# A change to a kernel

A Trainium2 kernel in Tile for eight cores. Each change is traced through the code before it is run; then its result is given, and at the end why.

## The inputs

From the reference program:

~~~python
D_MODEL = 1024
BATCH = 1
SEQ = 1024
DEPTH = 2
N_POOL_LAYERS = DEPTH // 2
N_ATTN_LAYERS = DEPTH - N_POOL_LAYERS
POOL_WINDOWS = (2, 4, 8, 16)
N_POOL_GROUPS = len(POOL_WINDOWS)
POOL_GROUP_WIDTH = D_MODEL // N_POOL_GROUPS
HEAD_DIM = 64
N_HEADS = D_MODEL // HEAD_DIM
Q_BLOCK = 128
ATTN_SCALE = HEAD_DIM ** -0.5
NEG_BIG = -1e30
N_GROUPS = 4
EXPERTS_PER_GROUP = 4
N_EXPERTS = N_GROUPS * EXPERTS_PER_GROUP
TOP_K = 2
D_EXPERT = D_MODEL // 4
EPS = 1e-6
kernel_name = "yoco_pool_fox_hmoe_trunk"
_drawn_inputs = setup_float32
def setup_float32(seed: int = 0) -> dict:
    key = jax.random.key(0)
    ks = jax.random.split(key, 21)
    f32 = jnp.float32
    D = D_MODEL
    HD_ALL = N_HEADS * HEAD_DIM
    GW = POOL_GROUP_WIDTH
    def nrm(k, shape, fan_in):
        return jax.random.normal(k, shape, f32) * fan_in ** -0.5
    def gain(k, shape):
        return 1.0 + 0.02 * jax.random.normal(k, shape, f32)
    return {
        "x": jax.random.normal(ks[0], (BATCH, SEQ, D), f32),
        "mix_norm": gain(ks[1], (DEPTH, D)),
        "ffn_norm": gain(ks[2], (DEPTH, D)),
        "pool_w": nrm(ks[3], (N_POOL_LAYERS, N_POOL_GROUPS, GW, GW), GW),
        "pool_scale": 0.5 + 0.05 * jax.random.normal(ks[4], (N_POOL_LAYERS, D), f32),
        "kv_norm": gain(ks[5], (D,)),
        "w_k": nrm(ks[6], (D, HD_ALL), D),
        "w_v": nrm(ks[7], (D, HD_ALL), D),
        "w_f": nrm(ks[8], (D, N_HEADS), D),
        "b_f": 2.0 + 0.5 * jax.random.normal(ks[9], (N_HEADS,), f32),
        "w_q": nrm(ks[10], (N_ATTN_LAYERS, D, HD_ALL), D),
        "w_o": nrm(ks[11], (N_ATTN_LAYERS, HD_ALL, D), HD_ALL),
        "router_g": nrm(ks[12], (DEPTH, D, N_GROUPS), D),
        "router_g_b": 0.01 * jax.random.normal(ks[13], (DEPTH, N_GROUPS), f32),
        "router_e": nrm(ks[14], (DEPTH, D, N_EXPERTS), D),
        "router_e_b": 0.01 * jax.random.normal(ks[15], (DEPTH, N_EXPERTS), f32),
        "w_gate": nrm(ks[16], (DEPTH, N_EXPERTS, D, D_EXPERT), D),
        "w_up": nrm(ks[17], (DEPTH, N_EXPERTS, D, D_EXPERT), D),
        "w_down": nrm(ks[18], (DEPTH, N_EXPERTS, D_EXPERT, D), D_EXPERT),
        "final_norm": gain(ks[19], (D,)),
    }
def setup_float32(seed=0):
    import zlib
    import numpy as np
    out = dict(_drawn_inputs(seed))
    spreads = {}
    factors = {'kv_norm': 3.462, 'router_g_b': 4.47, 'router_e_b': 3.584, 'final_norm': 2.836}
    for name, (base, spread) in spreads.items():
        noise = np.random.default_rng([zlib.crc32(name.encode()), seed]).standard_normal(out[name].shape)
        drawn = base * np.exp(spread * noise) if base else spread * noise
        out[name] = __import__('jax').numpy.asarray(drawn.astype(out[name].dtype))
    for name, factor in factors.items():
        out[name] = (out[name] * factor).astype(out[name].dtype)
    return out
def setup_inputs():
    return {k: jnp.asarray(v).astype(jnp.bfloat16) for k, v in setup_float32(0).items()}
~~~

## The kernel

This version passes the check below. Parts that the changes do not touch are left out, as marked.

~~~python
import numpy as np
import ml_dtypes
from concourse import mybir
import concourse.bass as bass
BF = mybir.dt.bfloat16
F32 = mybir.dt.float32
A = mybir.AluOpType
ACTF = mybir.ActivationFunctionType
AX = mybir.AxisListType
G = [list(range(8))]
EPS = 1e-6
CAP = 32
NEG = -1e30
def input_shard_spec():
    return {}
def _consts():
    p = np.arange(128)
    ident = np.eye(128)
    tri_strict = (p[:, None] < p[None, :]).astype(np.float32)
    tri_incl = (p[:, None] <= p[None, :]).astype(np.float32)
    mask_qk = np.where(p[None, :] > p[:, None], NEG, 0.0)
    mask_kq = np.where(p[:, None] > p[None, :], NEG, 0.0)
# ... lines 23 to 27 left out
    cb = np.concatenate([ident, tri_strict, mask_qk, mask_kq, np.ones((128, 128)), blk.reshape(128, 256)], axis=1)
# ... lines 29 to 43 left out
def kernel(tc, ins, outs):
# ... lines 45 to 52 left out
    with tc.sbuf_pool(name="cst", bufs=1) as cst, tc.sbuf_pool(name="wk", bufs=1) as wk, \
            tc.sbuf_pool(name="wp", bufs=2) as wp, \
            tc.psum_pool(name="psb", bufs=2) as psb, tc.psum_pool(name="psm", bufs=4) as psm:
        def sb(shape, dt, name, tag=None):
            return wk.tile(shape, dt, name=name, tag=tag or name)
        def mid(dt=F32, shape=None):
            return psm.tile(shape or ([128, 512] if dt == F32 else [128, 1024]), dt, name="mid", tag="mid")
        def big():
            return psb.tile([128, 1024], F32, name="big", tag="big")
# ... lines 62 to 67 left out
        bnd = cst.tile([128, 4, 128], BF, name="bnd")
        bndh = cst.tile([16, 4, 128], BF, name="bndh")
        nc.sync.dma_start(out=bnd[:], in_=band_d[bass.ds(pid * 128, 128), :].rearrange("p (g t) -> p g t", g=4))
        nc.sync.dma_start(out=bndh[:], in_=bandh_d[bass.ds(pid * 16, 16), :].rearrange("p (g t) -> p g t", g=4))
        cb = cst.tile([128, 7, 128], BF, name="cb")
        gr = cst.tile([40, 128], BF, name="gr")
# ... lines 74 to 76 left out
        nc.scalar.dma_start(out=cb[:], in_=cb_d[:, :].rearrange("p (a b) -> p a b", a=7))
        ident, tri_s, mqk, mkq, onesb = (cb[:, i] for i in range(5))
        pw = cst.tile([128, 4, 2, 256], BF, name="pw")
        nc.sync.dma_start(out=pw[:], in_=ins["pool_w"][0].rearrange("g (k p) d -> p g k d", p=128))
        psc = cst.tile([128, 1024], BF, name="psc", tag="psc")
        nc.sync.dma_start(out=psc[:], in_=ins["pool_scale"][0:1, :].broadcast_to([128, 1024]))
        cf = cst.tile([128, 640], F32, name="cf")
        nc.sync.dma_start(out=cf[:], in_=cf_d[:, :])
        tri_f, ones_f, ident_f = cf[:, 0:128], cf[:, 128:256], cf[:, 512:640]
        iota = cf[:, 256:512].rearrange("p (s r q) -> p s r q", s=2, r=8)
        rw = cst.tile([128, 2, 8, 20], BF, name="rw")
        rbias = cst.tile([128, 2, 20], BF, name="rbias")
        def load_router(l):
            nc.sync.dma_start(out=rw[:, l, :, 0:4], in_=ins["router_g"][l].rearrange("(k p) e -> p k e", p=128))
            nc.sync.dma_start(out=rw[:, l, :, 4:20], in_=ins["router_e"][l].rearrange("(k p) e -> p k e", p=128))
            nc.sync.dma_start(out=rbias[:, l, 0:4], in_=ins["router_g_b"][l:l + 1, :].broadcast_to([128, 4]))
            nc.sync.dma_start(out=rbias[:, l, 4:20], in_=ins["router_e_b"][l:l + 1, :].broadcast_to([128, 16]))
        load_router(0)
        def load_experts(l, gate=None):
            t = {}
            for j in range(2):
                g = wk.tile([128, 8, 256], BF, name="eg", tag=f"eg{j}")
                u = wk.tile([128, 8, 256], BF, name="eu", tag=f"eu{j}")
                d = wk.tile([128, 2, 1024], BF, name="ed", tag=f"ed{j}")
                eid = bass.ds(eids[j], 1)
                if gate is not None:
                    for t_ in (g, u, d):
                        nc.vector.tensor_copy(t_[0:1, 0, 0:1], gate)
                nc.sync.dma_start(out=g[:], in_=ins["w_gate"][l, eid].rearrange("e (k p) f -> p (e k) f", p=128))
                nc.sync.dma_start(out=u[:], in_=ins["w_up"][l, eid].rearrange("e (k p) f -> p (e k) f", p=128))
                nc.sync.dma_start(out=d[:], in_=ins["w_down"][l, eid].rearrange("e (k p) f -> p (e k) f", p=128))
                t[j] = (g, u, d)
            return t
        eids = [nc.sync.snap(pid * 2), nc.sync.snap(pid * 2 + 1)]
        gB = cst.tile([128, 1024], BF, name="gB0", tag="gB")
        nc.sync.dma_start(out=gB[:], in_=ins["ffn_norm"][0:1, :].broadcast_to([128, 1024]))
        experts0 = load_experts(0)
        wf = cst.tile([128, 8, 16], BF, name="wf")
        nc.sync.dma_start(out=wf[:], in_=ins["w_f"].rearrange("(k p) e -> p k e", p=128))
        fbias = cst.tile([1, 16], BF, name="fbias")
        nc.sync.dma_start(out=fbias[:], in_=ins["b_f"].rearrange("(o e) -> o e", o=1))
        load_router(1)
        def gated(tile, ap, chunks, gate):
            c0, n = chunks[0], len(chunks)
            nc.vector.tensor_copy(tile[0:1].rearrange("p (c t) f -> p c t f", t=2)[:, c0:c0 + n, 0, 0:1], gate.unsqueeze(1).broadcast_to([1, n, 1]))
            for c in chunks:
                nc.sync.dma_start(out=tile[:, 2 * c:2 * c + 2], in_=ap[256 * c:256 * c + 256].rearrange("(k p) f -> p k f", p=128))
        wkk = wk.tile([128, 8, 1024], BF, name="sqk", tag="sqk")
        wqq = wk.tile([128, 8, 1024], BF, name="sqq", tag="sqq")
        wvv = wk.tile([128, 8, 1024], BF, name="sqv", tag="sqv")
        xin = [[sb([128, 8, 8, CAP], BF, f"xin{l}{j}") for j in range(2)] for l in range(2)]
        yin = [[sb([128, 2, 1024], BF, f"yin{l}{j}") for j in range(2)] for l in range(2)]
        Kt = [sb([128, 8, 128], BF, f"Kt{e}") for e in range(2)]
        Qt = [sb([128, 8, 128], BF, f"Qt{e}") for e in range(2)]
        va = sb([128, 8, 2, 66], BF, "va")
        lin = sb([128, 8, 2], F32, "lin")
        axi = sb([128, 8, 4], F32, "axi")
        oin = sb([128, 8, 128], BF, "oin")
        fin = sb([128, 8, 1024], BF, "fin")
        shared = [t[:] for l in range(2) for t in xin[l] + yin[l]] + [t[:] for t in Kt + Qt] + [va[:], lin[:], axi[:], oin[:], fin[:]]
        wz = cst.tile([128, 512], BF, name="wz")
        nc.vector.memset(wz[:], 0.0)
        wps = mid()
        for _ in range(14):
            nc.tensor.matmul(wps[:], lhsT=wz[:, 0:128], rhs=wz[:], start=True, stop=True)
        def warm(n, after):
            with tc.issue_after(after.ins):
                ps = mid()
                for _ in range(n):
                    nc.tensor.matmul(ps[:], lhsT=wz[:, 0:128], rhs=wz[:], start=True, stop=True)
        mhalf = cst.tile([128, 1], F32, name="mhalf")
        nc.gpsimd.memset(mhalf[:], -0.5)
        def sumsq(src, ss, parts=128):
            junk = sb([128, 1024], BF, "junk")
            nc.scalar.activation(junk[0:parts, 0:512], src[:, 0:512], ACTF.Square, scale=1.0 / 32, accum_out=ss[:, 0:1])
            nc.vector.tensor_tensor_reduce(out=junk[0:parts, 512:1024], in0=src[:, 512:1024], in1=src[:, 512:1024],
                                           scale=1.0 / 1024, scalar=EPS, op0=A.mult, op1=A.add, accum_out=ss[:, 1:2])
        def rsqrt(inv, ss, parts):
            nc.vector.tensor_tensor(out=ss[:, 0:1], in0=ss[:, 0:1], in1=ss[:, 1:2], op=A.add)
            nc.gpsimd.tensor_tensor(out=inv[:], in0=ss[:, 0:1], in1=mhalf[0:parts], op=A.pow)
        def rms_inv(src, name):
            ss = sb([128, 2], F32, name + "ss")
            sumsq(src, ss)
            inv = sb([128, 1], F32, name + "inv")
            rsqrt(inv, ss, 128)
            return inv
        gps = mid(BF)
        nc.tensor.transpose(gps[:, 0:40], gr[:], ident[0:40, 0:40])
        gc = cst.tile([128, 5, 8], F32, name="gc")
        nc.vector.tensor_copy(gc[:].rearrange("p a b -> p (a b)"), gps[:, 0:40])
        rwg0 = cst.tile([128, 8, 20], F32, name="rwg0")
        nc.gpsimd.tensor_tensor(out=rwg0[:], in0=rw[:, 0], in1=gc[:, 2, :].unsqueeze(2).broadcast_to([128, 8, 20]), op=A.mult)
        rwg1 = cst.tile([128, 8, 20], BF, name="rwg1")
        nc.gpsimd.tensor_tensor(out=rwg1[:], in0=rw[:, 1], in1=gc[:, 3, :].unsqueeze(2).broadcast_to([128, 8, 20]), op=A.mult)
        cctx = tc.collective(replica_groups=G, shared_outs=shared, sems=17)
        cc = cctx.__enter__()
        nsem = [0]
        def a2a(o, i, pat="R p S f -> S p R f", repeat=False, sizes=None):
            s = cc.sems[nsem[0]]
            nsem[0] += 1
            kw = {"repeat": pat} if repeat else {"rearrange": pat}
            inc = cc.remote_dma_broadcast_einops(o, i, remote_sem=s, sizes=sizes, **kw)
            cc.wait_inc(s, inc, acquire=[o])
        fl3 = lambda t: t[:].rearrange("p a b -> p (a b)")
# ... lines 181 to 209 left out
        for s in range(2):
# ... lines 211 to 216 left out
            nc.vector.tensor_tensor(out=h[:, sl], in0=h[:, sl], in1=xs[:, sl], op=A.add)
        def transposes(hn):
            tp = mid(BF)
            for k in range(8):
                nc.tensor.transpose(tp[:, k * 128:(k + 1) * 128], hn[:, k * 128:(k + 1) * 128], ident)
            return tp
        def moe(l, experts, gB, gate1=None, gate2=None, gate3=None):
# ... lines 224 to 260 left out
            P = sb([128, 2, 2, 8, 16], BF, "P")
# ... lines 262 to 275 left out
            den = sb([128, 1], F32, "den")
# ... lines 277 to 279 left out
            for j in range(2):
                xsrc = sb([128, 8, 8, CAP], BF, f"xsrc{j}")
                for kp in range(4):
# ... lines 283 to 288 left out
                    for s_ in range(2):
# ... lines 290 to 292 left out
                        else:
                            nc.vector.tensor_copy(dst, src[:, :, :, s_])
                a2a(xin[l][j][:].rearrange("p r k s -> p r (k s)"), xsrc[:].rearrange("p r k s -> p r (k s)"))
            warm(10, last)
            gps2 = mid(BF)
            gr_ = gat[:].rearrange("p (r j) -> p r j", j=2)
            for j in range(2):
                Pg = sb([128, 2, 8, 16], BF, f"Pg{j}")
                nc.gpsimd.tensor_tensor(out=Pg[:], in0=P[:, j], in1=gr_[:, :, j].unsqueeze(1).unsqueeze(3).broadcast_to([128, 2, 8, 16]), op=A.mult)
                for s in range(2):
                    nc.tensor.transpose(gps2[:, (2 * j + s) * 128:(2 * j + s + 1) * 128], Pg[:, s].rearrange("p r q -> p (r q)"), ident)
            GT = sb([128, 4, 128], BF, "GT")
            nc.vector.tensor_copy(GT[:].rearrange("p a b -> p (a b)"), gps2[:, 0:512])
            if gate1:
                gate1(xsrc[0:1, 7, 7, 31:32])
            for j in range(2):
                wg, wu, wd = experts[j]
                x_ = xin[l][j]
                hh = sb([128, 2, 2, 8, 16], BF, f"hh{j}")
                for f in range(2):
                    gu = big()
                    gp, up = gu[:, 0:512], gu[:, 512:1024]
                    for k in range(8):
                        nc.tensor.matmul(gp[:, 0:256], lhsT=wg[:, k, f * 128:(f + 1) * 128], rhs=x_[:, :, k, :], start=k == 0, stop=k == 7)
                    for k in range(8):
                        nc.tensor.matmul(up[:, 0:256], lhsT=wu[:, k, f * 128:(f + 1) * 128], rhs=x_[:, :, k, :], start=k == 0, stop=k == 7)
                    sil = wp.tile([128, 256], F32, name="sil", tag="sil")
                    nc.scalar.activation(sil[:], gp[:, 0:256], ACTF.Silu)
                    v4 = lambda t: t.rearrange("p (r s q) -> p r s q", r=8, s=2)
                    nc.vector.tensor_tensor(out=hh[:, f].rearrange("p s r q -> p r s q"), in0=v4(up[:, 0:256]), in1=v4(sil[:]), op=A.mult)
                ysrc = sb([128, 2, 1024], BF, "ysrc", f"xsrc{j}")
                for s in range(2):
                    yp = [mid(), mid()]
                    for f in range(2):
                        lh = hh[:, f, s].rearrange("p r q -> p (r q)")
                        for n in range(2):
                            last = nc.tensor.matmul(yp[n][:], lhsT=lh, rhs=wd[:, f, 512 * n:512 * n + 512], start=f == 0, stop=f == 1)
                    nc.scalar.activation(ysrc[:, s, 0:512], yp[0][:], ACTF.Copy)
                    nc.vector.tensor_copy(ysrc[:, s, 512:1024], yp[1][:])
                gate = gate2 if j == 0 else gate3
                if gate:
                    gate(ysrc[0:1, 1, 1023:1024])
                a2a(yin[l][j][:].rearrange("p s d -> p (s d)"), ysrc[:].rearrange("p s d -> p (s d)"), pat="R (S a) d -> S (R a) d", sizes={"a": 16})
            warm(10, last)
            cp = big()
            for j in range(2):
                for s in range(2):
                    for n in range(2):
                        nc.tensor.matmul(cp[:, 512 * n:512 * n + 512], lhsT=GT[:, 2 * j + s], rhs=yin[l][j][:, s, 512 * n:512 * n + 512],
                                         start=(j == 0 and s == 0), stop=(j == 1 and s == 1))
            for n in range(2):
                sl = slice(512 * n, 512 * n + 512)
                nc.vector.tensor_tensor(out=h[:, sl], in0=cp[:, sl], in1=h[:, sl], op=A.add)
            overflow(l, hn, sel, posx, gat)
        def overflow(l, hn, sel, posx, gat):
# ... lines 348 to 351 left out
            cmx = sb([1, 1], mybir.dt.int32, "cmx")
            nc.vector.tensor_reduce(out=cmx[:], in_=nps[0:1, 0:16], axis=AX.X, op=A.max)
            over = nc.values_load(cmx[0:1, 0:1], min_val=0, max_val=128)
            with tc.If(over > CAP):
                go = sb([128, 16], F32, "go")
                nc.vector.scalar_tensor_tensor(out=go[:], in0=posx[:], scalar=CAP + 0.5, in1=gat[:], op0=A.is_gt, op1=A.mult)
                tp = transposes(hn)
                hTg = sb([128, 8, 128], BF, "hTg", "hT")
                nc.vector.tensor_copy(fl3(hTg), tp[:])
                for e in range(16):
                    ce = nc.values_load(cnt[0:1, e:e + 1], min_val=0, max_val=128)
                    with tc.If(ce > CAP):
                        op = big()
                        for f in range(2):
                            g = sb([128, 8, 128], BF, "fbg", "pT0")
                            u = sb([128, 8, 128], BF, "fbu", "pT1")
                            d = sb([128, 1024], BF, "fbd", "pT2")
                            fs = slice(128 * f, 128 * f + 128)
                            nc.sync.dma_start(out=g[:], in_=ins["w_gate"][l, e, :, fs].rearrange("(k p) f -> p k f", p=128))
                            nc.sync.dma_start(out=u[:], in_=ins["w_up"][l, e, :, fs].rearrange("(k p) f -> p k f", p=128))
                            nc.sync.dma_start(out=d[:], in_=ins["w_down"][l, e, fs, :])
                            gp = mid()
                            for i, w in enumerate((g, u)):
                                for k in range(8):
                                    nc.tensor.matmul(gp[:, 128 * i:128 * i + 128], lhsT=w[:, k], rhs=hTg[:, k], start=k == 0, stop=k == 7)
                            sil = wp.tile([128, 256], F32, name="sil", tag="sil")
                            nc.scalar.activation(sil[:, 0:128], gp[:, 0:128], ACTF.Silu)
                            ho = sb([128, 128], BF, "ho", "ho")
                            nc.vector.tensor_tensor(out=ho[:], in0=gp[:, 128:256], in1=sil[:, 0:128], op=A.mult)
                            for n in range(2):
                                nc.tensor.matmul(op[:, 512 * n:512 * n + 512], lhsT=ho[:], rhs=d[:, 512 * n:512 * n + 512], start=f == 0, stop=f == 1)
                        for n in range(2):
                            sl = slice(512 * n, 512 * n + 512)
                            nc.vector.scalar_tensor_tensor(out=h[:, sl], in0=op[:, sl], scalar=go[:, e:e + 1], in1=h[:, sl], op0=A.mult, op1=A.add)
        fk = sb([128, 8, 128], BF, "fk")
        fq = sb([128, 8, 128], BF, "fq")
        nc.gpsimd.memset(fk[:], 0.0)
        nc.gpsimd.memset(fq[:], 0.0)
        for b0 in (0, 64):
            nc.gpsimd.memset(fk[:, :, b0 + 3:b0 + 5], 1.0)
            nc.gpsimd.memset(fq[:, :, b0:b0 + 3], 1.0)
        vones = cst.tile([128, 8, 2, 2], BF, name="vones")
        nc.gpsimd.memset(vones[:], 1.0)
        def gate1(g):
            gated(wkk, ins["w_k"], (0, 1, 2, 3), g)
        def gate2(g):
            gated(wqq, ins["w_q"][0], (0, 1, 2), g)
        def gate3(g):
            gated(wqq, ins["w_q"][0], (3,), g)
            gated(wvv, ins["w_v"], (0, 1, 2, 3), g)
        moe(0, experts0, gB, gate1, gate2, gate3)
        inva = rms_inv(h, "a1")
        hn1 = sb([128, 1024], BF, "hn")
        nc.scalar.activation(hn1[:, 0:512], h[:, 0:512], ACTF.Copy, scale=inva[:])
        nc.vector.tensor_scalar(out=hn1[:, 512:1024], in0=h[:, 512:1024], scalar1=inva[:], scalar2=None, op0=A.mult)
        hTk = sb([128, 8, 128], BF, "hTk", "hT")
        hTq = sb([128, 8, 128], BF, "hTq")
        tps = []
        for half in range(2):
            tp = mid(BF)
            for kk in range(4):
                k = 4 * half + kk
                nc.tensor.transpose(tp[:, kk * 128:(kk + 1) * 128], hn1[:, k * 128:(k + 1) * 128], ident)
            tps.append(tp)
        def gained(dst, half, vec):
            hk = slice(4 * half, 4 * half + 4)
            nc.vector.tensor_tensor(out=dst[:, hk], in0=tps[half][:, 0:512].rearrange("p (a b) -> p a b", a=4),
                                    in1=gc[:, vec, hk].unsqueeze(2).broadcast_to([128, 4, 128]), op=A.mult)
        gained(hTk, 0, 4)
        for k in range(4, 8):
# ... lines 422 to 426 left out
        for k in range(8):
            nc.tensor.matmul(fps[:, 0:16], lhsT=hTk[:, k], rhs=wf[:, k], start=False, stop=k == 7)
        lf = sb([128, 8, 2], F32, "lf")
        fpr = fps[:, 0:16].rearrange("p (s e) -> p s e", e=2)
        for e in range(2):
            nc.scalar.activation(lf[:, :, 1 - e], fpr[:, :, e], ACTF.Softplus, scale=-1.0)
        a2a(lin[:], lf[:])
        def projT(wt, src, dst, scale):
            for hf in range(2):
                pp = mid()
                for s in range(4):
                    for k in range(8):
                        nc.tensor.matmul(pp[:, s * 128:(s + 1) * 128], lhsT=wt[:, k, (4 * hf + s) * 128:(4 * hf + s + 1) * 128], rhs=src[:, k], start=k == 0, stop=k == 7)
                nc.scalar.activation(dst[:, 4 * hf:4 * hf + 4].rearrange("p a b -> p (a b)"), pp[:], ACTF.Copy, scale=scale)
        flat = fl3
        hd = [slice(64, 128), slice(0, 64)]
        ag = [slice(0, 64), slice(64, 128)]
        ksrc = sb([128, 8, 128], BF, "ksrc")
        projT(wkk, hTk, ksrc, 1.0)
        for e in range(2):
            a2a(Kt[e][hd[e]], ksrc[hd[e]])
        qsrc = sb([128, 8, 128], BF, "qsrc")
        projT(wqq, hTq, qsrc, 0.125)
        for e in range(2):
            a2a(Qt[e][hd[e]], qsrc[hd[e]])
        sq2 = sb([128, 8, 128], BF, "sq2", "pT0")
        qk = sb([128, 8, 128], BF, "qk", "pT1")
        for hf in range(2):
            sl = slice(512 * hf, 512 * hf + 512)
            nc.vector.tensor_tensor(out=flat(sq2)[:, sl], in0=flat(qsrc)[:, sl], in1=flat(qsrc)[:, sl], op=A.mult)
            nc.vector.tensor_tensor(out=flat(qk)[:, sl], in0=flat(qsrc)[:, sl], in1=flat(ksrc)[:, sl], op=A.mult)
        vsrc = sb([128, 8, 2, 66], BF, "vsrc")
        nc.gpsimd.memset(vsrc[:, :, :, 64:66], 1.0)
        vps = [mid(), mid()]
        e01 = cb[:, 5:7, 0]
        axs = sb([128, 8, 4], F32, "axs")
        for n in range(2):
            for k in range(8):
                last = nc.tensor.matmul(vps[n][:], lhsT=hTk[:, k], rhs=wvv[:, k, 512 * n:512 * n + 512], start=k == 0, stop=k == 7)
            if n == 0:
                qp = mid()
                for b in range(8):
                    nc.tensor.matmul(qp[:, 4 * b:4 * b + 2], lhsT=sq2[:, b], rhs=e01, start=True, stop=True)
                    nc.tensor.matmul(qp[:, 4 * b + 2:4 * b + 4], lhsT=qk[:, b], rhs=e01, start=True, stop=True)
                nc.vector.tensor_copy(axs[:].rearrange("p a b -> p (a b)"), qp[:, 0:32])
                a2a(axi[:], axs[:])
            nc.scalar.activation(vsrc[:, 4 * n:4 * n + 4, :, 0:64], vps[n][:].rearrange("p (a e d) -> p a e d", a=4, e=2), ACTF.Copy)
        a2a(va[:].rearrange("p r e d -> p r (e d)"), vsrc[:].rearrange("p r e d -> p r (e d)"))
        woo = wk.tile([128, 8, 1024], BF, name="woo", tag="sqq")
        gated(woo, ins["w_o"][0], (0, 1, 2, 3), vsrc[0:1, 7, 1, 0:1])
        experts1 = load_experts(1, vsrc[0:1, 7, 1, 0:1])
        gB1 = cst.tile([128, 1024], BF, name="gB1", tag="gB")
        nc.sync.dma_start(out=gB1[:], in_=ins["ffn_norm"][1:2, :].broadcast_to([128, 1024]))
        fgb = cst.tile([128, 1024], BF, name="fgb", tag="psc")
        nc.sync.dma_start(out=fgb[:], in_=ins["final_norm"].rearrange("(o e) -> o e", o=1).broadcast_to([128, 1024]))
        pre = [sb([128, 8, 2], F32, f"pre{i}") for i in range(2)]
        nc.vector.memset(pre[0][:, 0], 0.0)
        nc.vector.tensor_copy(pre[0][:, 1:8], lin[:, 0:7])
        for i, d in enumerate((1, 2, 4)):
            p0, p1 = pre[i % 2], pre[1 - i % 2]
            nc.vector.tensor_copy(p1[:, 0:d], p0[:, 0:d])
            nc.vector.tensor_tensor(out=p1[:, d:8], in0=p0[:, d:8], in1=p0[:, 0:8 - d], op=A.add)
        Fp = mid()
        nc.tensor.matmul(Fp[:, 0:16], lhsT=tri_f, rhs=lin[:].rearrange("p a b -> p (a b)"), start=True, stop=False)
        nc.tensor.matmul(Fp[:, 0:16], lhsT=ones_f, rhs=pre[1][:].rearrange("p a b -> p (a b)"), start=False, stop=True)
        Fv = Fp[:, 0:16].rearrange("p (r e) -> p r e", e=2)
        Fr = sb([128, 8, 2], F32, "Fr")
# ... lines 494 to 496 left out
        for i in range(3):
            dst = fk[:].rearrange("p r (e c) -> p r e c", e=2)[:, :, :, i]
            nc.vector.tensor_copy(dst, prev[:])
            if i < 2:
                nc.vector.tensor_tensor(out=Fr[:], in0=prev[:], in1=dst, op=A.subtract)
                prev = Fr
        def aug_rows(src, dsts):
            for e in range(2):
                ps = mid(BF)
                for b in range(8):
                    nc.tensor.transpose(ps[:, b * 128:(b + 1) * 128], src[:, b], ident)
                if e == 0:
                    nc.vector.tensor_copy(flat(dsts[e])[ag[e]], ps[ag[e]])
                else:
                    nc.scalar.activation(flat(dsts[e])[ag[e]], ps[ag[e]], ACTF.Copy)
        def set_shift(val):
            v = fq[:].rearrange("p r (e c) -> p r e c", e=2)
            nc.vector.tensor_copy(v[:, :, :, 3], val)
            nc.vector.tensor_tensor(out=v[:, :, :, 4], in0=val, in1=v[:, :, :, 3], op=A.subtract)
            aug_rows(fq, Qt)
        aug_rows(fk, Kt)
        sqj = sb([128, 8, 128], BF, "sqj", "junk")
        nc.scalar.activation(flat(sqj)[hd[0]], flat(Kt[0])[hd[0]], ACTF.Square)
        nc.vector.tensor_tensor(out=flat(sqj)[hd[1]], in0=flat(Kt[1])[hd[1]], in1=flat(Kt[1])[hd[1]], op=A.mult)
        km = sb([128, 2], F32, "km")
        for e in range(2):
            kp = big()
            for n in range(2):
                last = nc.tensor.matmul(kp[:, 512 * n:512 * n + 512], lhsT=cb[:, 5 + e], rhs=flat(sqj)[:, 512 * n:512 * n + 512], start=True, stop=True)
            nc.vector.tensor_reduce(out=km[:, e:e + 1], in_=kp[:], axis=AX.X, op=A.max)
        warm(8, last)
        bnd2 = sb([128, 8, 2], F32, "bnd2")
        nc.vector.scalar_tensor_tensor(out=bnd2[:], in0=axi[:, :, 0:2], scalar=1.03,
                                       in1=km[:].unsqueeze(1).broadcast_to([128, 8, 2]), op0=A.mult, op1=A.mult)
        bm = sb([128, 8, 2], F32, "bm")
        sqrt = nc.scalar.activation(bm[:], bnd2[:], ACTF.Sqrt)
        ex1 = sb([1, 1], F32, "ex1")
        with tc.issue_after(sqrt.ins):
            nc.scalar.activation(ex1[:], mhalf[0:1], ACTF.Exp)
        sh = sb([128, 8, 2], F32, "sh")
        nc.vector.scalar_tensor_tensor(out=sh[:], in0=Fn[:], scalar=-1.0, in1=bm[:], op0=A.mult, op1=A.subtract)
        set_shift(sh[:])
        bad = sb([128, 8, 2], F32, "bad")
        nc.vector.tensor_tensor(out=bad[:], in0=bm[:], in1=axi[:, :, 2:4], op=A.subtract)
        badb = sb([128, 16], BF, "badb")
        nc.vector.tensor_scalar(out=badb[:], in0=bad[:].rearrange("p a b -> p (a b)"), scalar1=70.0, scalar2=None, op0=A.is_gt)
        bps = mid()
        nc.tensor.matmul(bps[:, 0:16], lhsT=onesb, rhs=badb[:], start=True, stop=True)
        bflag = sb([1, 1], mybir.dt.int32, "bflag")
        nc.vector.tensor_reduce(out=bflag[:], in_=bps[0:1, 0:16], axis=AX.X, op=A.max)
        unsafe = nc.values_load(bflag[0:1, 0:1], min_val=0, max_val=128)
        with tc.If(unsafe > 0):
# ... lines 549 to 552 left out
            for b in range(8):
                for e in range(2):
                    sp = big()
                    nk = (b + 1) * 128
                    for n0 in range(0, nk, 512):
                        n1 = min(nk, n0 + 512)
                        last = n1 == nk
                        nc.tensor.matmul(sp[:, n0:n1], lhsT=Qt[e][:, b], rhs=flat(Kt[e])[:, n0:n1], start=True, stop=not last)
                        if last:
                            nc.tensor.matmul(sp[:, nk - 128:nk], lhsT=ident, rhs=mqk, start=False, stop=True)
                    nc.vector.tensor_reduce(out=mneg[:, b, e:e + 1], in_=sp[:, 0:nk], axis=AX.X, op=A.max, negate=True)
            set_shift(mneg[:])
        osrc = sb([128, 8, 128], BF, "osrc", "ksrc")
        npt = [0]
        for c in (1, 0):
            for e in range(2):
                K, Q = Kt[e], Qt[e]
                op = mid()
                opv = op[:, 0:264].rearrange("p (q d) -> p q d", q=4)
                first = True
                for j0 in range(0, 4 * c + 4, 2):
                    sp = big()
                    pT = sb([128, 1024], BF, "pT", f"pT{npt[0] % 4}")
                    npt[0] += 1
                    lay = []
                    for j in (j0, j0 + 1):
                        q0 = max(0, j - 4 * c)
                        w = 512 - 128 * q0
                        if j == j0:
                            base = 0
                        else:
                            base = lay[0][3] if lay[0][3] + w <= 512 else 512
                        lay.append((j, q0, base, w))
                        o = sp[:, base:base + w]
                        diag = j >= 4 * c
                        nc.tensor.matmul(o, lhsT=K[:, j], rhs=flat(Q)[:, 512 * c + 128 * q0:512 * c + 512], start=True, stop=not diag)
                        if diag:
                            nc.tensor.matmul(sp[:, base:base + 128], lhsT=ident, rhs=mkq, start=False, stop=True)
                    tot = lay[1][2] + lay[1][3]
                    nc.scalar.activation(pT[:, 0:tot], sp[:, 0:tot], ACTF.Exp)
                    for j, q0, base, w in lay:
                        for q in range(q0, 4):
                            last = nc.tensor.matmul(opv[:, q, 0:65], lhsT=pT[:, base + 128 * (q - q0):base + 128 * (q - q0) + 128], rhs=va[:, j, 1 - e, 0:65],
                                             start=first, stop=(j == 4 * c + q), skip_group_check=True)
                            first = False
                rec = sb([128, 4], F32, f"rec{c}{e}")
                nc.vector.reciprocal(rec[:], opv[:, :, 64])
                nc.vector.tensor_tensor(out=osrc[:, 4 * c:4 * c + 4, hd[e]], in0=opv[:, :, 0:64], in1=rec[:].unsqueeze(2).broadcast_to([128, 4, 64]), op=A.mult)
        a2a(oin[:], osrc[:])
        warm(10, last)
        oT = sb([128, 8, 128], BF, "oT", "hT")
        otp = [mid(BF), mid(BF)]
        for k in range(8):
            nc.tensor.transpose(otp[k // 4][:, (k % 4) * 128:(k % 4 + 1) * 128], oin[:, k], ident)
        nc.scalar.activation(fl3(oT)[:, 0:512], otp[0][:, 0:512], ACTF.Copy)
        nc.vector.tensor_copy(fl3(oT)[:, 512:1024], otp[1][:, 0:512])
        wop = big()
        for n in range(2):
            for k in range(8):
                nc.tensor.matmul(wop[:, 512 * n:512 * n + 512], lhsT=oT[:, k], rhs=woo[:, k, 512 * n:512 * n + 512], start=k == 0, stop=k == 7)
            sl = slice(512 * n, 512 * n + 512)
            nc.vector.tensor_tensor(out=h[:, sl], in0=wop[:, sl], in1=h[:, sl], op=A.add)
        moe(1, experts1, gB1)
        invf = rms_inv(h, "fin")
        fo = sb([128, 1024], BF, "fo", "hn")
        nc.vector.scalar_tensor_tensor(out=fo[:], in0=h[:], scalar=invf[:], in1=fgb[:], op0=A.mult, op1=A.mult)
        a2a(fin[:], fo[:], pat="R p f -> S p R f", repeat=True)
        cctx.__exit__(None, None, None)
        nc.sync.dma_start(out=outs[0][0].rearrange("(r p) d -> p r d", p=128), in_=fin[:])
~~~

## The check

Each version is built for the chip and then run in the instruction-level simulator with its race detector on. The run must end, and the outputs must be finite and agree with the reference within bounds. A version can fail by a data race, a semaphore race, a deadlock, NaN or inf, wrong values, a read of memory that it has not written, or a refusal by the build. The simulator fills memory that was never written with NaN and refuses most reads of bytes that still belong to an earlier tile. Tile gives a tile its slot at its first write; tiles of one tag take their slots in the order in which the code first writes them, while other ready work may be reordered; a deadlock over slots is found when the kernel is built. The race detector takes semaphore waits and drains, with what follows from them, as order. Queue order serves between TensorE's matmuls and transposes, except in the row-tile case below; on another engine it does not order a compute instruction's write after an earlier compute instruction's read, whatever the distance. It also counts as data races, when nothing orders them, two engines on one PSUM bank and 32-partition quadrant, reads included; two matmuls from different row tiles of one tiling mode into one bank and quadrant; and two Pool instructions in which different Q7 cores both read or both write the same 16 partitions, the cores being counted from each operand's start partition. A wait on an engine's compute instruction covers its earlier compute instructions. Most reads of SBUF or PSUM bytes last written under another tensor's name are refused, padding included.

## Change 1, to the kernel above

~~~diff
--- before.py
+++ after.py
@@ -101,7 +101,7 @@
                 eid = bass.ds(eids[j], 1)
                 if gate is not None:
                     for t_ in (g, u, d):
-                        nc.vector.tensor_copy(t_[0:1, 0, 0:1], gate)
+                        nc.gpsimd.tensor_copy(t_[0:1, 0, 0:1], gate)
                 nc.sync.dma_start(out=g[:], in_=ins["w_gate"][l, eid].rearrange("e (k p) f -> p (e k) f", p=128))
                 nc.sync.dma_start(out=u[:], in_=ins["w_up"][l, eid].rearrange("e (k p) f -> p (e k) f", p=128))
                 nc.sync.dma_start(out=d[:], in_=ins["w_down"][l, eid].rearrange("e (k p) f -> p (e k) f", p=128))
@@ -116,9 +116,9 @@
         fbias = cst.tile([1, 16], BF, name="fbias")
         nc.sync.dma_start(out=fbias[:], in_=ins["b_f"].rearrange("(o e) -> o e", o=1))
         load_router(1)
-        def gated(tile, ap, chunks, gate):
+        def gated(tile, ap, chunks, gate, eng=None):
             c0, n = chunks[0], len(chunks)
-            nc.vector.tensor_copy(tile[0:1].rearrange("p (c t) f -> p c t f", t=2)[:, c0:c0 + n, 0, 0:1], gate.unsqueeze(1).broadcast_to([1, n, 1]))
+            (eng or nc.vector).tensor_copy(tile[0:1].rearrange("p (c t) f -> p c t f", t=2)[:, c0:c0 + n, 0, 0:1], gate.unsqueeze(1).broadcast_to([1, n, 1]))
             for c in chunks:
                 nc.sync.dma_start(out=tile[:, 2 * c:2 * c + 2], in_=ap[256 * c:256 * c + 256].rearrange("(k p) f -> p k f", p=128))
         wkk = wk.tile([128, 8, 1024], BF, name="sqk", tag="sqk")
@@ -128,7 +128,7 @@
         yin = [[sb([128, 2, 1024], BF, f"yin{l}{j}") for j in range(2)] for l in range(2)]
         Kt = [sb([128, 8, 128], BF, f"Kt{e}") for e in range(2)]
         Qt = [sb([128, 8, 128], BF, f"Qt{e}") for e in range(2)]
-        va = sb([128, 8, 2, 66], BF, "va")
+        va = sb([128, 8, 256], BF, "va")
         lin = sb([128, 8, 2], F32, "lin")
         axi = sb([128, 8, 4], F32, "axi")
         oin = sb([128, 8, 128], BF, "oin")
@@ -390,8 +390,8 @@
         for b0 in (0, 64):
             nc.gpsimd.memset(fk[:, :, b0 + 3:b0 + 5], 1.0)
             nc.gpsimd.memset(fq[:, :, b0:b0 + 3], 1.0)
-        vones = cst.tile([128, 8, 2, 2], BF, name="vones")
-        nc.gpsimd.memset(vones[:], 1.0)
+        nc.gpsimd.memset(va[:, :, 0:64], 1.0)
+        nc.gpsimd.memset(va[:, :, 192:256], 1.0)
         def gate1(g):
             gated(wkk, ins["w_k"], (0, 1, 2, 3), g)
         def gate2(g):
@@ -449,36 +449,6 @@
         projT(wqq, hTq, qsrc, 0.125)
         for e in range(2):
             a2a(Qt[e][hd[e]], qsrc[hd[e]])
-        sq2 = sb([128, 8, 128], BF, "sq2", "pT0")
-        qk = sb([128, 8, 128], BF, "qk", "pT1")
-        for hf in range(2):
-            sl = slice(512 * hf, 512 * hf + 512)
-            nc.vector.tensor_tensor(out=flat(sq2)[:, sl], in0=flat(qsrc)[:, sl], in1=flat(qsrc)[:, sl], op=A.mult)
-            nc.vector.tensor_tensor(out=flat(qk)[:, sl], in0=flat(qsrc)[:, sl], in1=flat(ksrc)[:, sl], op=A.mult)
-        vsrc = sb([128, 8, 2, 66], BF, "vsrc")
-        nc.gpsimd.memset(vsrc[:, :, :, 64:66], 1.0)
-        vps = [mid(), mid()]
-        e01 = cb[:, 5:7, 0]
-        axs = sb([128, 8, 4], F32, "axs")
-        for n in range(2):
-            for k in range(8):
-                last = nc.tensor.matmul(vps[n][:], lhsT=hTk[:, k], rhs=wvv[:, k, 512 * n:512 * n + 512], start=k == 0, stop=k == 7)
-            if n == 0:
-                qp = mid()
-                for b in range(8):
-                    nc.tensor.matmul(qp[:, 4 * b:4 * b + 2], lhsT=sq2[:, b], rhs=e01, start=True, stop=True)
-                    nc.tensor.matmul(qp[:, 4 * b + 2:4 * b + 4], lhsT=qk[:, b], rhs=e01, start=True, stop=True)
-                nc.vector.tensor_copy(axs[:].rearrange("p a b -> p (a b)"), qp[:, 0:32])
-                a2a(axi[:], axs[:])
-            nc.scalar.activation(vsrc[:, 4 * n:4 * n + 4, :, 0:64], vps[n][:].rearrange("p (a e d) -> p a e d", a=4, e=2), ACTF.Copy)
-        a2a(va[:].rearrange("p r e d -> p r (e d)"), vsrc[:].rearrange("p r e d -> p r (e d)"))
-        woo = wk.tile([128, 8, 1024], BF, name="woo", tag="sqq")
-        gated(woo, ins["w_o"][0], (0, 1, 2, 3), vsrc[0:1, 7, 1, 0:1])
-        experts1 = load_experts(1, vsrc[0:1, 7, 1, 0:1])
-        gB1 = cst.tile([128, 1024], BF, name="gB1", tag="gB")
-        nc.sync.dma_start(out=gB1[:], in_=ins["ffn_norm"][1:2, :].broadcast_to([128, 1024]))
-        fgb = cst.tile([128, 1024], BF, name="fgb", tag="psc")
-        nc.sync.dma_start(out=fgb[:], in_=ins["final_norm"].rearrange("(o e) -> o e", o=1).broadcast_to([128, 1024]))
         pre = [sb([128, 8, 2], F32, f"pre{i}") for i in range(2)]
         nc.vector.memset(pre[0][:, 0], 0.0)
         nc.vector.tensor_copy(pre[0][:, 1:8], lin[:, 0:7])
@@ -500,6 +470,47 @@
             if i < 2:
                 nc.vector.tensor_tensor(out=Fr[:], in0=prev[:], in1=dst, op=A.subtract)
                 prev = Fr
+        sq2 = sb([128, 8, 128], BF, "sq2", "pT0")
+        qk = sb([128, 8, 128], BF, "qk", "pT1")
+        for hf in range(2):
+            sl = slice(512 * hf, 512 * hf + 512)
+            nc.vector.tensor_tensor(out=flat(sq2)[:, sl], in0=flat(qsrc)[:, sl], in1=flat(qsrc)[:, sl], op=A.mult)
+            nc.vector.tensor_tensor(out=flat(qk)[:, sl], in0=flat(qsrc)[:, sl], in1=flat(ksrc)[:, sl], op=A.mult)
+        vsrc = sb([128, 8, 128], BF, "vsrc")
+        e01 = cb[:, 5:7, 0]
+        axs = sb([128, 8, 4], F32, "axs")
+        def vproj(n):
+            vp = mid()
+            for k in range(8):
+                nc.tensor.matmul(vp[:], lhsT=hTk[:, k], rhs=wvv[:, k, 512 * n:512 * n + 512], start=k == 0, stop=k == 7)
+            src = vp[:].rearrange("p (a e d) -> p a e d", a=4, e=2)
+            for e in range(2):
+                nc.scalar.activation(vsrc[:, 4 * n:4 * n + 4, 64 * e:64 * e + 64], src[:, :, 1 - e], ACTF.Copy)
+        vproj(0)
+        qp = mid()
+        for b in range(8):
+            nc.tensor.matmul(qp[:, 4 * b:4 * b + 2], lhsT=sq2[:, b], rhs=e01, start=True, stop=True)
+            nc.tensor.matmul(qp[:, 4 * b + 2:4 * b + 4], lhsT=qk[:, b], rhs=e01, start=True, stop=True)
+        nc.vector.tensor_copy(axs[:].rearrange("p a b -> p (a b)"), qp[:, 0:32])
+        a2a(axi[:], axs[:])
+        sqj = sb([128, 8, 128], BF, "sqj", "junk")
+        nc.scalar.activation(flat(sqj)[hd[0]], flat(Kt[0])[hd[0]], ACTF.Square)
+        nc.vector.tensor_tensor(out=flat(sqj)[hd[1]], in0=flat(Kt[1])[hd[1]], in1=flat(Kt[1])[hd[1]], op=A.mult)
+        km = sb([128, 2], F32, "km")
+        for e in range(2):
+            kp = big()
+            for n in range(2):
+                last = nc.tensor.matmul(kp[:, 512 * n:512 * n + 512], lhsT=cb[:, 5 + e], rhs=flat(sqj)[:, 512 * n:512 * n + 512], start=True, stop=True)
+            nc.vector.tensor_reduce(out=km[:, e:e + 1], in_=kp[:], axis=AX.X, op=A.max)
+        vproj(1)
+        a2a(va[:, :, 64:192], vsrc[:])
+        woo = wk.tile([128, 8, 1024], BF, name="woo", tag="sqq")
+        gated(woo, ins["w_o"][0], (0, 1, 2, 3), vsrc[0:1, 7, 127:128], nc.gpsimd)
+        experts1 = load_experts(1, vsrc[0:1, 7, 127:128])
+        gB1 = cst.tile([128, 1024], BF, name="gB1", tag="gB")
+        nc.sync.dma_start(out=gB1[:], in_=ins["ffn_norm"][1:2, :].broadcast_to([128, 1024]))
+        fgb = cst.tile([128, 1024], BF, name="fgb", tag="psc")
+        nc.sync.dma_start(out=fgb[:], in_=ins["final_norm"].rearrange("(o e) -> o e", o=1).broadcast_to([128, 1024]))
         def aug_rows(src, dsts):
             for e in range(2):
                 ps = mid(BF)
@@ -515,15 +526,6 @@
             nc.vector.tensor_tensor(out=v[:, :, :, 4], in0=val, in1=v[:, :, :, 3], op=A.subtract)
             aug_rows(fq, Qt)
         aug_rows(fk, Kt)
-        sqj = sb([128, 8, 128], BF, "sqj", "junk")
-        nc.scalar.activation(flat(sqj)[hd[0]], flat(Kt[0])[hd[0]], ACTF.Square)
-        nc.vector.tensor_tensor(out=flat(sqj)[hd[1]], in0=flat(Kt[1])[hd[1]], in1=flat(Kt[1])[hd[1]], op=A.mult)
-        km = sb([128, 2], F32, "km")
-        for e in range(2):
-            kp = big()
-            for n in range(2):
-                last = nc.tensor.matmul(kp[:, 512 * n:512 * n + 512], lhsT=cb[:, 5 + e], rhs=flat(sqj)[:, 512 * n:512 * n + 512], start=True, stop=True)
-            nc.vector.tensor_reduce(out=km[:, e:e + 1], in_=kp[:], axis=AX.X, op=A.max)
         warm(8, last)
         bnd2 = sb([128, 8, 2], F32, "bnd2")
         nc.vector.scalar_tensor_tensor(out=bnd2[:], in0=axi[:, :, 0:2], scalar=1.03,
@@ -592,12 +594,12 @@
                     nc.scalar.activation(pT[:, 0:tot], sp[:, 0:tot], ACTF.Exp)
                     for j, q0, base, w in lay:
                         for q in range(q0, 4):
-                            last = nc.tensor.matmul(opv[:, q, 0:65], lhsT=pT[:, base + 128 * (q - q0):base + 128 * (q - q0) + 128], rhs=va[:, j, 1 - e, 0:65],
+                            last = nc.tensor.matmul(opv[:, q, 0:65], lhsT=pT[:, base + 128 * (q - q0):base + 128 * (q - q0) + 128], rhs=va[:, j, 63 + 65 * e:128 + 65 * e],
                                              start=first, stop=(j == 4 * c + q), skip_group_check=True)
                             first = False
                 rec = sb([128, 4], F32, f"rec{c}{e}")
-                nc.vector.reciprocal(rec[:], opv[:, :, 64])
-                nc.vector.tensor_tensor(out=osrc[:, 4 * c:4 * c + 4, hd[e]], in0=opv[:, :, 0:64], in1=rec[:].unsqueeze(2).broadcast_to([128, 4, 64]), op=A.mult)
+                nc.vector.reciprocal(rec[:], opv[:, :, 64 * e])
+                nc.vector.tensor_tensor(out=osrc[:, 4 * c:4 * c + 4, hd[e]], in0=opv[:, :, 1 - e:65 - e], in1=rec[:].unsqueeze(2).broadcast_to([128, 4, 64]), op=A.mult)
         a2a(oin[:], osrc[:])
         warm(10, last)
         oT = sb([128, 8, 128], BF, "oT", "hT")
~~~

### Trace

1. The diff, in order.
- `load_experts`: the gate copies into `g`, `u`, `d` move from VectorE to GpSimd.
- `gated`: gains `eng=None`; the default stays VectorE.
- `va`: [128,8,2,66] becomes [128,8,256], still in `shared`.
- `vones` and its memset go; two Pool memsets fill `va[:, :, 0:64]` and `va[:, :, 192:256]`.
- The q·q, q·k, V projection, `woo`, `experts1`, `gB1`, `fgb` block moves after the `fk` loop; `vsrc` becomes [128,8,128]; V goes through `vproj(n)`.
- `sqj`/`km` moves between the `axi` exchange and `vproj(1)`, ahead of `aug_rows`.
- Attention: `rhs=va[:, j, 63 + 65 * e:128 + 65 * e]`; the denominator is column `64 * e`; the numerator is `1 - e:65 - e`.

2. The gate copies. `vsrc[0:1, 7, 127:128]` has shape [1,1], as the old gate had; `t_[0:1, 0, 0:1]` is [1,1], and `gated` broadcasts to [1,4,1]. Both operands are bf16 in SBUF, so GpSimd's lack of PSUM access does not matter. Which write fills the gate element? `vproj(1)` with e=1 writes rows 4:8, columns 64:128, hence [7,127]. Each later DMA overwrites the copied element, and Tile derives the wait from that overlap. All Pool operands start at partition 0, so the same Q7 core serves partition 0 each time. Closed by the common start partition and the tracked overlap.

3. Tags of those loads. `woo` takes `sqq`, last read by `projT(wqq, ...)`; `eg`, `eu` and `ed` were last read in `moe(0)`; `gB1` and `fgb` follow their earlier users in both orders. No producer of those readers waits for `woo` or `experts1`. No slot cycle arises.

4. The layout of `va`, by hand. Row stride is 256 elements: 0..63 ones, 64..191 received data, 192..255 ones. In `vproj`, slot e of `vsrc` takes `src[:, :, 1 - e]`, each [128,4,64] on both sides; n=0 fills rows 0:4, n=1 rows 4:8. So `va` 64:128 holds projected half 1 and 128:192 holds half 0.
For e=0 the read is 63:128: one column of ones, then half 1. The old code read `va[:, j, 1 - e, 0:65]`, half 1 followed by a one. `opv` column 0 is the sum and 1:65 the values; the code reads column 0 and `1:65`.
For e=1 the read is 128:193: half 0, then the one at 192. Column 64 is the sum, 0:64 the values, and the code reads those. Widths are 65, 64 and 64. Head order matches the old kernel.

5. Starting the moving operand at element 63 puts it 126 bytes into a row. The Trainium skill's SBUF page requires alignment only to the element size, 2 bytes for bf16. The fp32 PSUM read at `opv` column 1 is 4-byte aligned. Each q block of `op` still has stride 66, and 264 columns times 4 bytes stay in one bank. Legal.

6. Who writes `va` before the matmuls? Column 63 comes from the first memset, 64..191 from the exchange, 192 from the second memset, all under `va`. The matmul read overlaps both memset and acquired regions, so Tile gives TensorE a dependency on Pool as well as on `cc.wait_inc(s, inc, acquire=[o])`. No column it reads is unwritten.

7. May a peer's remote write meet a local memset? The memsets stand after `cctx.__enter__()`, so peers could be permitted to write early. In each 512-byte row, memsets write bytes 0..127 and 384..511; the exchange writes `va[:, :, 64:192]`, bytes 128..383. A run is 128 × 2 = 256 bytes. The sets share no byte on any partition, row 0, 3 or 7 alike. Does the collective accept a sliced destination and local writes beside it? `Kt[e][hd[e]]` is already a sliced destination of a shared tile, whose other partitions `aug_rows` writes locally; here the split is by column, a harder case for a coarse tracker, but the bytes are disjoint. The DMA page warns that SDMA does read-modify-write below 512 bytes; it states this as a line-rate condition, and the old exchange's 264-byte runs were below it too. The byte ranges close the ordering question.

8. The exchange shapes. The pattern `R p S f -> S p R f` gets `vsrc[:]` [128,8,128] and a destination [128,8,128]: f = 128 on both sides. Semaphore count: four per `moe` twice is 8, then `lin` 1, K 2, Q 2, `axi` 1, `va` 1, `oin` 1, `fin` 1, total 17, equal to `sems=17`. The order `axi` then `va` is unchanged, and each uses its own semaphore.

9. PSUM slots. `mid` has four: first writes now run `Fp`, `vp(0)`, `qp`, `vp(1)`, then the `aug_rows` tiles. Each `vp` is emptied by two ScalarE copies into `vsrc`, and `qp` by one VectorE copy into `axs`. Even if an unseen line kept `Fp` alive longer, three slots remain, and no evacuation depends on a later `mid`. `km` uses the two `big` slots, each reduced by VectorE. K is sent before `km` waits for it, on every core, independently of V. No cross-core circle.

10. Moved reads. `sq2`/`qk` read `qsrc` and `ksrc` before `osrc` reuses tag `ksrc`; `pT0` and `pT1` are still first taken by them before the `pT` tiles. `sqj` takes `junk` after the norm's use. It reads `Kt[0]` partitions 64..127 and `Kt[1]` 0..63, acquired by the K exchanges; `aug_rows` writes the opposite halves. So its earlier place changes no value. `last` in `warm(8, last)` is the final `km` matmul, already issued on TensorE; `vproj` assigns no `last`.

11. Removed names. The `vones` memset has no printed reader, and the old ones in `vsrc[..., 64:66]` are replaced by `va` columns. Lines 422 to 426, 494 to 496 and 549 to 552 are left out and not guessed at. Space: `va` 2112 to 4096 bytes, `vsrc` 2112 to 2048, `vones` 64 removed, so about 1.9 KiB more; the total cannot be formed.

12. Weighing. No printed line yields a fault. The riskiest new access is the local memset into shared `va` beside peers' writes; the disjoint byte ranges of step 7 close it, and the overlap of step 6 orders the readers. Small doubt remains over space and the unseen collective machinery. The forecast is that the version passes.

Verdict before the run: it passes the check (chance of passing: 84 in 100).

### Result

The version passed the check.

## Why change 1 passed

A near version was refused by the build:

~~~text
AssertionError: tensor_tensor on nc.gpsimd: divide with in0 dt.float32, in1 dt.float32 and out dt.bfloat16 has no Pool-engine datapath: with a floating-point out the Pool engine runs only pow, or add, subtract and mult on floating-point inputs (neuron-cc: NCC_IBIR766 "the Pool engine only supports pow/add/subtract/mult for float TensorTensor", or NCC_IXCG966 / NCC_IXCG083 when in0 is a 32- or 64-bit integer); use nc.vector.tensor_tensor
~~~

From that version to this one (the hunks that bear on the fault; 3 others are left out):

~~~diff
--- before.py
+++ after.py
@@ -592,18 +594,23 @@
                     nc.scalar.activation(pT[:, 0:tot], sp[:, 0:tot], ACTF.Exp)
                     for j, q0, base, w in lay:
-                        last = nc.tensor.matmul(op[:, 128 * q0:512], lhsT=va[:, j, 128 * e:128 * e + 128], rhs=pT[:, base:base + w],
-                                                start=j == 0, stop=j == 4 * c + 3)
-                den = wp.tile([128, 512], F32, name="den", tag="sil")
-                if c == 0 and e == 1:
-                    nc.scalar.activation(den[hd[e]], op[hd[1 - e]], ACTF.Copy)
-                else:
-                    nc.vector.tensor_copy(den[hd[e]], op[hd[1 - e]])
-                nc.gpsimd.tensor_tensor(out=flat(osrc)[hd[e], 512 * c:512 * c + 512], in0=op[hd[e]], in1=den[hd[e]], op=A.divide)
+                        for q in range(q0, 4):
+                            last = nc.tensor.matmul(opv[:, q, 0:65], lhsT=pT[:, base + 128 * (q - q0):base + 128 * (q - q0) + 128], rhs=va[:, j, 63 + 65 * e:128 + 65 * e],
+                                             start=first, stop=(j == 4 * c + q), skip_group_check=True)
+                            first = False
+                rec = sb([128, 4], F32, f"rec{c}{e}")
+                nc.vector.reciprocal(rec[:], opv[:, :, 64 * e])
+                nc.vector.tensor_tensor(out=osrc[:, 4 * c:4 * c + 4, hd[e]], in0=opv[:, :, 1 - e:65 - e], in1=rec[:].unsqueeze(2).broadcast_to([128, 4, 64]), op=A.mult)
         a2a(oin[:], osrc[:])
         warm(10, last)
+        oT = sb([128, 8, 128], BF, "oT", "hT")
+        otp = [mid(BF), mid(BF)]
+        for k in range(8):
+            nc.tensor.transpose(otp[k // 4][:, (k % 4) * 128:(k % 4 + 1) * 128], oin[:, k], ident)
+        nc.scalar.activation(fl3(oT)[:, 0:512], otp[0][:, 0:512], ACTF.Copy)
+        nc.vector.tensor_copy(fl3(oT)[:, 512:1024], otp[1][:, 0:512])
         wop = big()
         for n in range(2):
             for k in range(8):
-                nc.tensor.matmul(wop[:, 512 * n:512 * n + 512], lhsT=oin[:, k], rhs=woo[:, k, 512 * n:512 * n + 512], start=k == 0, stop=k == 7)
+                nc.tensor.matmul(wop[:, 512 * n:512 * n + 512], lhsT=oT[:, k], rhs=woo[:, k, 512 * n:512 * n + 512], start=k == 0, stop=k == 7)
             sl = slice(512 * n, 512 * n + 512)
             nc.vector.tensor_tensor(out=h[:, sl], in0=wop[:, sl], in1=h[:, sl], op=A.add)
~~~

The easiest place to break was the new denominator layout. Ones now lie beside the values in `va`, filled by `nc.gpsimd.memset(va[:, :, 0:64], 1.0)` and `nc.gpsimd.memset(va[:, :, 192:256], 1.0)`, while the exchange writes only `va[:, :, 64:192]`. The slice `63 + 65 * e:128 + 65 * e` gives 63:128 and 128:193, so the sum lands in `opv` column 0 or 64, and `nc.vector.reciprocal(rec[:], opv[:, :, 64 * e])` and `1 - e:65 - e` follow it. The exchanged data and the ones share no byte, and readers wait for the count through `acquire=[o]`, since `cc.wait_inc` itself holds nothing.

The near version normalised with `nc.gpsimd.tensor_tensor(... in0=op[hd[e]], in1=den[hd[e]], op=A.divide)`. The message states the rule: with a floating-point output Pool runs only pow, add, subtract and mult, so that divide is refused. Its `in0` is also a PSUM tile, which the Trainium skill's PSUM page bars to GpSimd, though the message names only the divide. Here the normalisation stays on VectorE as a reciprocal and a mult. The operations this change moves to Pool are bf16 SBUF copies; the memsets it replaces were on Pool already. Both lie outside that rule.

On a chip. No chip run of this version is shown, and a pass in the simulator leaves that open.

The trace in hindsight. The forecast was right. Steps 4 to 7 decided it: the column ranges, the writers of `va`, and disjoint bytes. Step 3 is not shown by the printed code at "`gB1` and `fgb` follow their earlier users": `fgb` takes tag `psc`, and that tag's reader stands in no printed line, so this rested on left-out lines; the same holds for `gB`, whose reads inside `moe` are not printed. The pass is consistent with it. Step 9's order "first writes now run `Fp`, `vp(0)`, `qp`, `vp(1)`" is that of the moved part, from `Fp` onward; the `projT` tiles come before. Step 10 is false at "first taken by them": `fbg` and `fbu` in `overflow` take tags `pT0` and `pT1` earlier, in `moe(0)`; what holds is that `sq2` and `qk` still come before the `pT` tiles. The count of 17 semaphores recounts correctly. Step 11 is slightly off at "about 1.9 KiB more": by the shapes it is 4096 − 2112 − 64 − 64 = 1856 bytes, about 1.8 KiB. The pass settles the doubts over space and the sliced shared destination.

To carry over. When normalisation or copies are moved between engines, check each operation and operand memory against what that engine runs; when constants are packed beside exchanged data, recount the byte ranges and the slices read.
